# A change to a kernel

A Trainium2 kernel in raw Bass. Each change is traced through the code before it is run; then its result is given, and at the end why.

## The inputs

From the reference program:

~~~python
D_MODEL = 1024
BATCH = 1
SEQ = 512
DEPTH = 2
GRID_W = 64
Q_BLOCK = 128
ROPE_THETA = 10000.0
EPS = 1e-6
GQA_HEADS = 8
GQA_KV_HEADS = 2
GQA_GROUP = GQA_HEADS // GQA_KV_HEADS
GQA_HEAD_DIM = 64
GQA_WIDTH = GQA_HEADS * GQA_HEAD_DIM
GQA_KV_WIDTH = GQA_KV_HEADS * GQA_HEAD_DIM
MLA_HEADS = 8
MLA_Q_RANK = 256
MLA_KV_RANK = 128
MLA_NOPE_DIM = 64
MLA_ROPE_DIM = 32
MLA_V_DIM = 64
MLA_QK_DIM = MLA_NOPE_DIM + MLA_ROPE_DIM
MLA_WIDTH = MLA_HEADS * MLA_V_DIM
MIX_WIDTH = GQA_WIDTH + MLA_WIDTH
IN_SIZES = (GQA_WIDTH, GQA_KV_WIDTH, GQA_KV_WIDTH, MLA_Q_RANK, MLA_KV_RANK + MLA_ROPE_DIM)
IN_WIDTH = sum(IN_SIZES)
IN_OFFSETS = tuple(int(v) for v in np.cumsum(IN_SIZES)[:-1])
MEM_TOKENS = 256
MEM_HEADS = 4
MEM_HEAD_DIM = 128
MEM_WIDTH = MEM_HEADS * MEM_HEAD_DIM
N_EXPERTS = 16
EXPERT_FF = 512
EC_CAPACITY_FACTOR = 2
CTX_LEN = 256
N_GROUPS = 4
GROUP_W = D_MODEL // N_GROUPS
HEAD_DIM = 64
N_HEADS = GROUP_W // HEAD_DIM
NA_WIN_ROWS = 8
NA_WIN_COLS = 16
def setup_inputs(seed=0):
    out = dict(first_inputs(seed))
    for name, value in second_inputs(seed + 1).items():
        if name != "x":
            out[name + "_2"] = value
    return out
def setup_inputs(seed=0):
    import zlib
    import numpy as np
    out = dict(_drawn_inputs(seed))
    spreads = {}
    factors = {'gqa_q_norm': 3.982,
     'gqa_k_norm': 3.686,
     'mla_q_norm': 3.524,
     'out_norm_gqa': 2.927,
     'out_norm_mla': 3.155,
     'ln_mem': 8.0,
     'ln_mem_kv': 8.0,
     'ln_ffn': 3.695,
     'ln_final': 2.809,
     'norm1_g_2': 7.996,
     'norm2_g_2': 4.569,
     'na_rpb_2': 41.251,
     'sgu_ln_g_2': 8.0,
     'sgu_ln_b_2': 8.0,
     'sgu_b_2': 8.0,
     'diff_lq1_2': 8.0,
     'diff_lk1_2': 8.0,
     'diff_lq2_2': 8.0,
     'diff_lk2_2': 8.0,
     'diff_subln_g_2': 64.0,
     'final_g_2': 9.061}
    for name, (base, spread) in spreads.items():
        noise = np.random.default_rng([zlib.crc32(name.encode()), seed]).standard_normal(out[name].shape)
        drawn = base * np.exp(spread * noise) if base else spread * noise
        out[name] = __import__('jax').numpy.asarray(drawn.astype(out[name].dtype))
    for name, factor in factors.items():
        out[name] = (out[name] * factor).astype(out[name].dtype)
    return out
~~~

## The kernel

This version passes the check below. Parts that the changes do not touch are left out, as marked.

~~~python
import math
from contextlib import ExitStack
import numpy as np
import concourse.bass as bass
from concourse import mybir
from concourse.alu_op_type import AluOpType as ALU
F32 = mybir.dt.float32
F32R = mybir.dt.float32r
ACT = mybir.ActivationFunctionType
AX = mybir.AxisListType.X
ADD, MUL, SUB, MAX = ALU.add, ALU.mult, ALU.subtract, ALU.max
P = 128
D = 1024
KD = D // P
T = 512
TB = T // P
# ... lines 17 to 19 left out
HQ = 8
NOPE, ROPE = 64, 32
QK = NOPE + ROPE
EXPERTS, CAP, FF = 16, 64, 512
# ... lines 24 to 26 left out
GRID = 64
ROWS = T // GRID
# ... lines 29 to 34 left out
WINDOW = (0, 8, 24, 32)
WIDE = 32 * ROWS
# ... lines 37 to 63 left out
def constants():
# ... lines 65 to 83 left out
    def angles(dim, base=10000.0):
        axis = dim // 2
        inv = (f(base) ** (-np.arange(0, axis, 2, dtype=f) / f(axis))).astype(f)
        return np.concatenate([row[:, None] * inv, col[:, None] * inv], 1).astype(f)
    ag, am = angles(64), angles(32)
    tabs = np.zeros((P, 6, T), f)
    tabs[:, 0] = np.cos(ag).T[np.arange(P) % 32]
# ... lines 91 to 98 stand in the diff
    tabs[:, 5] = np.sin(am).T[pick]
    def dft(n):
        a = 2.0 * np.pi * ((np.arange(n)[:, None] * np.arange(n)[None, :]) % n) / n
        return np.cos(a), np.sin(a)
    def rows(a):
# ... lines 104 to 114 left out
    qc, kc = np.arange(GRID)[:, None], np.arange(GRID)[None, :]
# ... lines 116 to 119 left out
    slots = np.tile(np.arange(CAP, dtype=f), (P, 1))
    misc = np.concatenate([mask, slots], 1)
    return {"k_mats": mats, "k_tabs": tabs.reshape(P, -1), "k_fourier": fourier, "k_misc": np.ascontiguousarray(misc)}
def spans(n, width):
    return [(c, min(c + width, n)) for c in range(0, n, width)]
HEAD_ORDER = [h for j in range(4) for h in (j, 4 + j)]
# ... lines 126 to 132 stand in the diff
    "w_kv_b": [((0, 128), (0, 1024))],
    "w_q_b": [((0, 256), (0, 1024))],
    "w_o": [(ROWS_ALL, c) for c in spans(1024, 256)],
# ... lines 136 to 156 left out
    lead, (rows, cols) = a.shape[:-2], a.shape[-2:]
# ... lines 158 to 167 left out
        self.known, self.sems, self.at = known, sems, {}
    def put(self, key, value):
        assert key not in self.at, key
        self.at[key] = value
    def after(self, key):
        sem, value = self.known[key] if self.known is not None else ("tensor_step", 1)
        return self.sems[sem], value
class Done:
    def __init__(self, steps, name):
        self.steps, self.name, self.count = steps, name, 0
    def __call__(self, *keys):
        self.count += 1
        for key in keys:
# ... lines 181 to 190 left out
        self.steps, self.name, self.slots, self.n, self.owner, self.former = steps, name, slots, 0, {}, None
    def take(self, key):
        slot = self.n % len(self.slots)
        self.n += 1
        self.former = self.free(self.owner[slot]) if slot in self.owner else None
        self.owner[slot] = key
        self.steps.put(("slot", self.name, key), slot)
        return self.slots[slot]
# ... lines 199 to 206 left out
    def get(self, key):
        known = self.steps.known
        return self.slots[0 if known is None else known[("slot", self.name, key)]]
# ... lines 210 to 212 left out
    def free(self, key):
        return ("free", self.name, key)
def build(nc, A, known):
    ctx = ExitStack()
    with ctx:
        def sem(name):
            return ctx.enter_context(nc.semaphore(name))
# ... lines 220 to 222 left out
        after = st.after
# ... lines 224 to 238 left out
        def sb(name, n, dtype=F32, stack=ctx):
            return stack.enter_context(nc.sbuf_tensor(name, [P, n], dtype))
# ... lines 241 to 252 left out
        def rounded(name, at, n):
            with ExitStack() as place:
                if at:
                    sb(f"below_{name}", at, stack=place)
                return sb(name, n, F32R, stack=place)
# ... lines 258 to 271 left out
        class Carve:
            def __init__(self, at=0):
                self.at = at
            def __call__(self, *dims):
                n = int(np.prod(dims))
                self.at += n
                assert self.at <= ARENA, (self.at, ARENA)
                return self.shaped(arena[:, self.at - n:self.at], dims)
            def shaped(self, a, dims):
                if len(dims) == 2:
                    a = a.rearrange("p (a b) -> p a b", a=dims[0])
                elif len(dims) == 3:
                    a = a.rearrange("p (a b c) -> p a b c", a=dims[0], b=dims[1])
                return a
            def rounded(self, name, *dims):
                at = self.at
                self(*dims)
                return self.shaped(rounded(name, at, self.at - at)[:, :], dims)
            def ring(self, name, n, *dims):
                return Ring(st, name, [self(*dims) for _ in range(n)])
        PB = Ring(st, "PB", banks[0:6])
        PB.pairs = [p[:, :] for p in pairs[0:3]]
        PO = Ring(st, "PO", banks[6:8])
        W = Ring(st, "W", [w[:, :] for w in weights])
# ... lines 296 to 386 left out
        dims_of = {key: dims for key, _, dims in chunks}
        load_order = [key for key, _, _ in chunks]
        WF = lambda key: ("free", "W", key)
# ... lines 390 to 396 stand in the diff
                  dict(feat=1, wave=2, w_u=(0, 3), w_sv=(1, 4), w_out0=(2, 3), w_nq=(0, 4), w_nk=(2, 3), w_s=1, w_nv=(0, 4), w_out2=(1, 3),
                       w_dv=(2, 4), w_dq=(0, 3), w_dk=(1, 4), w_out1=(2, 3), w_out3=(0, 4))]
# ... lines 399 to 423 left out
        for n, key in enumerate(load_order):
# ... lines 425 to 466 left out
        for l in range(L):
            t = f".mix{l}"
            c = Carve()
            b = dict(TAB=c(4, T), H=c(KD, T))
            b["HL"] = Carve(4 * T).rounded(f"mix_low{l}", KD, T)
# ... lines 472 to 482 stand in the diff
            b = dict(V=c(2, 512), KT=c(4, CT), H=c(KD, T), QT=c(4, T), MR=c(KD, CT), MNH=c.rounded(f"mem_high{l}", KD, CT))
            b.update(HL=Carve(4 * T).rounded(f"mem_tokens_low{l}", KD, T), MNL=Carve(16 * T).rounded(f"mem_low{l}", KD, CT))
            c = Carve(26 * T)
            b.update(HH=c.rounded(f"mem_tokens_high{l}", KD, T), O=c(4, T), OH=c.rounded(f"mem_out_high{l}", 4, T),
# ... lines 487 to 517 left out
        for l in range(L):
# ... lines 519 to 542 left out
            b["STAGE"] = nc.dram_tensor(f"na_stage{l}", (T, 256), F32, kind="Internal").ap()
# ... lines 544 to 554 left out
            b["STAGE"] = [nc.dram_tensor(f"df_stage{l}_{j}", (4, P, T + CT), F32, kind="Internal").ap() for j in range(2)]
# ... lines 556 to 568 left out
        def blocks_of(kind, l, pairs, n):
            return [(kind, l, j, q) for j in pairs for q in range(n)]
# ... lines 571 to 578 stand in the diff
            return [u for j in range(2) for u in units("d", l, [j], TB) + (units("dc", l, [j], 2) if l == 0 else [])]
        DF_LAG = 2
        def df_ends(u):
            return u[4] == 1 and u[3] == (TB if u[0] == "d" else 2) - 1
# ... lines 583 to 585 left out
        def df_okey(u):
            return ("o" + u[0], u[1], u[2])
        block = ctx.enter_context(nc.Block())
# ... lines 589 to 597 left out
        def _(eng):
            for i in range(4):
                eng.dma_start(X[:, 2 * i:2 * i + 2, :], A["x"].rearrange("(k p) t -> p k t", p=P)[:, 2 * i:2 * i + 2, :]).then_inc(small["xin", i], 16)
            def stack(l, j):
                S, n = B["df", l], T + CT if l == 0 else T
                to = S["STAGE"][j]
                for i in range(2):
                    eng.wait_ge(*after(("dkh", l, j, i)))
                eng.dma_start(to[0], S["KH"][:, j, :].bitcast(F32)).then_inc(staged_sem[j], 16)
                for i in range(2):
                    eng.wait_ge(*after(("dkl", l, j, i)))
                eng.dma_start(to[1], S["KL"][:, j, :].bitcast(F32)).then_inc(staged_sem[j], 16)
                eng.wait_ge(*after(("dql", l, j)))
                eng.dma_start(to[2, :, 0:n], S["QH"][:, j, 0:n].bitcast(F32)).then_inc(staged_sem[j], 16)
                eng.dma_start(to[3, :, 0:n], S["QL"][:, j, 0:n].bitcast(F32)).then_inc(staged_sem[j], 16)
# ... lines 613 to 616 left out
                for r in range(2):
                    for s in range(2):
                        rows = slice(64 * r + 32 * s, 64 * r + 32 * s + 32)
                        eng.dma_start(S["KS"][j][rows, :, :].bitcast(F32), by_row[s]).then_inc(stacked_sem[j], 16)
                        eng.dma_start(S["QS"][j][rows, :, 0:n].bitcast(F32), by_row[2 + r][:, :, 0:n]).then_inc(stacked_sem[j], 16)
# ... lines 622 to 632 left out
        def _(eng):
            done = Done(st, "tensor_step")
            meet = done.meet
            def weight(key):
                assert key in slot_of and key not in used, key
                used.append(key)
                eng.wait_ge(*after(("w", key)))
                return as_dims(weights[slot_of[key]], dims_of[key])
            def weight_parts(key, ready="split"):
                assert key in slot_of and key not in used, key
                used.append(key)
                eng.wait_ge(*after((ready, key)))
                return [as_dims(a, dims_of[key]) for a in parts_of(key)]
# ... lines 646 to 673 left out
            def tile3(key, lhs, rhs, n=T, free=(), needs=()):
                o = PB.take(key)[:, 0:n]
                if PB.former:
                    eng.wait_ge(*after(PB.former))
                for k, ((ah, al), (bh, bl)) in enumerate(zip(lhs, rhs)):
                    if needs:
                        eng.wait_ge(*after(needs[k]))
                    mm(o, ah, bh, k == 0, False)
                    mm(o, ah, bl, False, False)
                    i = mm(o, al, bh, False, k == len(lhs) - 1)
                i.then_inc(*done(("out", key), *free))
# ... lines 685 to 687 left out
            def tile(key, lhs, rhs, n=T, rows=P, free=(), ring=PB, needs=()):
                o = ring.take(key)[0:rows, 0:n]
                if ring.former:
                    eng.wait_ge(*after(ring.former))
                for k, (a, b) in enumerate(zip(lhs, rhs)):
                    if needs:
                        eng.wait_ge(*after(needs[k]))
                    i = mm(o, a, b, k == 0, k == len(lhs) - 1)
                i.then_inc(*done(("out", key), *free))
# ... lines 697 to 768 left out
            def values(us, S, V, blocks, okey, first, last, q):
# ... lines 770 to 778 left out
                rows = P // n
# ... lines 780 to 788 left out
            def shares(okey, S, nq, heads):
                eng.wait_ge(*after(("rs", okey)))
                o = take_bank(("rb", okey))
                r = S["RS"].get(okey)
                rows = P // heads
                for q in range(nq):
                    for h in range(heads):
                        i = mm(o[rows * h:rows * h + rows, q * P:(q + 1) * P], r[:, q * heads + h:q * heads + h + 1].broadcast_to([P, rows]), mat("ident"))
                i.then_inc(*done(("out", ("rb", okey)), S["RS"].free(okey)))
# ... lines 798 to 815 left out
            for l in range(L):
# ... lines 817 to 826 left out
                wcur = [None]
# ... lines 828 to 852 left out
                def gqa_score(pu):
                    _, _, j, q = pu
# ... lines 855 to 858 left out
                    for n, (a, b) in enumerate(((high, high), (high, low), (low, high))):
                        for h in range(2):
                            r = slice(64 * h, 64 * h + 64)
                            i = mm(o[h], a[r, 1 + j, q * P:q * P + P], b[r, 0, :], n == 0, n == 2)
                            if n == 2:
# ... lines 864 to 884 stand in the diff
                        w = wcur[0] = weight_parts(("w_in", l, 4))
                        tile3(("ckv", l), halves(w, 0), HP)
                    if i == 2:
                        norm_sums(("ckv", l), S, range(1), 1, "one128")
                        tile3(("kr", l), halves(wcur[0], 1), HP, free=(WF(("w_in", l, 4)),))
# ... lines 890 to 901 stand in the diff
                              lambda pu: (gqa_score if pu[0] == "g" else mla_score)(pu),
                              lambda u, c: (S["VG"][:, c, 64 * u[4]:64 * u[4] + 64] if u[0] == "g"
                                            else S["VM"][:, c, 64 * (2 * u[2] + u[4]):64 * (2 * u[2] + u[4]) + 64]),
# ... lines 905 to 919 left out
                for m in range(4):
                    if m % 2 == 0:
                        w = weight_parts(("w_mkv", l, m // 2))
                    tile3(("mk", l, m), halves(w, m % 2), MP, CT,
                          needs=[("mnl", l, k) for k in range(KD)] if m == 0 else (), free=(WF(("w_mkv", l, m // 2)),) if m % 2 else ())
# ... lines 925 to 939 left out
                def mem_score(pu):
                    _, _, j, q = pu
                    eng.wait_ge(*after(("mqc", l, j)))
                    eng.wait_ge(*after(("mkc", l, j)))
                    tile(("S", pu + (0,)), [S["QT"][:, j, q * P:q * P + P]], [S["KT"][:, j, :]], n=CT)
# ... lines 945 to 1119 left out
            for l in range(L):
# ... lines 1121 to 1246 left out
                def na_score(pu):
                    kind, _, j, q = pu
                    at = q * P + (0 if kind == "n" else T)
                    keys = slice(ROWS * WINDOW[q], ROWS * WINDOW[q] + WIDE)
                    products = (("QH", "KH"), ("QH", "KL"), ("QL", "KH"))
                    o = [take_bank(("S", u)) for u in heads_of(pu)]
                    rows = [slice(64 * h, 64 * h + 64) for h in range(2)]
# ... lines 1254 to 1277 left out
                def df_score(u, half):
                    kind, _, j, q, h = u
# ... lines 1280 to 1366 left out
                for n, (kind, s, i) in enumerate(ff_chunks()):
# ... lines 1368 to 1399 left out
                    else:
                        hid = S["HID"].get((l, s))
                        for m in range(4 * i, 4 * i + 4):
                            c = slice(P * (m % 4), P * (m % 4) + P)
                            for part, cols, N, tag in parts:
# ... lines 1405 to 1407 left out
                                tile3(("f2" + part, l, s, m), [(wh[:, k, c], wl[:, k, c]) for k in range(4)],
                                      [(hid[:, k, cols], hid[:, 4 + k, cols]) for k in range(4)], N,
                                      free=((WF(key),) if end else ()) + ((S["HID"].free((l, s)),) if end and i else ()),
                                      needs=[("hid", l, s, k) for k in range(4)] if m == 0 else ())
# ... lines 1412 to 1425 left out
        def _(eng):
# ... lines 1427 to 1451 left out
            def copy(dst, key, src, *keys, ring=PB, **k):
                eng.wait_ge(*after(("out", key)))
                act(dst, src, **k).then_inc(*done(ring.free(key), *keys))
# ... lines 1455 to 1479 left out
            def shares(okey, S, nq):
                b = S["RB"].take(okey)
                if S["RB"].former:
                    eng.wait_ge(*after(S["RB"].former))
                copy(b[:, 0:nq * P], ("rb", okey), PB.get(("rb", okey))[:, 0:nq * P], ("rbc", okey))
# ... lines 1485 to 1494 left out
            def split_high(key):
                eng.wait_ge(*after(("w", key)))
                if high_former[key]:
                    eng.wait_ge(*after(high_former[key]))
                act(parts_of(key)[0], raw_of(key)).then_inc(*done(("high", key)))
            def round_tiles(dst, src, needs, keys):
                for k, (a, b) in enumerate(zip(dst, src)):
                    eng.wait_ge(*after(needs(k)))
                    act(a, b).then_inc(*done(keys(k)))
# ... lines 1504 to 1511 left out
            for l in range(L):
# ... lines 1513 to 1519 left out
                def high(t):
                    eng.wait_ge(*after(("rope", l, t)))
                    act(S["H5R"][:, t, :], S["TA"].get(("g", l, t))).then_inc(*done(("high5", l, t)))
# ... lines 1523 to 1525 left out
                for t in range(5):
# ... lines 1527 to 1530 left out
                    if t in (1, 3):
                        split_high(("w_in", l, 3 + t // 2))
                    if t >= 2:
# ... lines 1534 to 1540 stand in the diff
                    eng.wait_ge(*after(("out", ("cq", l, j))))
                squares(("cq", l), S, [PB.get(("cq", l, j)) for j in range(2)])
                high(4)
                def mla_prep(h):
                    q = S["QM"].take((l, h))
# ... lines 1546 to 1558 stand in the diff
                def out_squares(n, br):
                    squares((br, l), S, [H[:, n * 4 + j, :] for j in range(4)], needs=lambda j: (br + "c", l, j))
                def mix_between(i):
# ... lines 1562 to 1565 left out
                    if i == 2:
                        root(("ckv", l), S)
# ... lines 1568 to 1583 stand in the diff
                out_squares(1, "om")
                M = B["mem", l]
# ... lines 1586 to 1602 left out
                eng.wait_ge(*after(("qmr", l, HQ - 1)))
# ... lines 1604 to 1749 left out
            for l in range(L):
# ... lines 1751 to 1839 left out
                keys = [k for j in range(2) for k in ([(("su", l, j), T)] + ([(("su", l, j, "c"), CT)] if both else []))]
# ... lines 1841 to 2062 left out
        def _(eng):
# ... lines 2064 to 2098 left out
            def apply(tag, S, src, dst, gains, names, n=T, ring=PO, frees=()):
                y = rstd(tag, S, ring, n)
                for k in range(len(src)):
                    keys = names(k) + ((S["Y"].free(tag),) if k == len(src) - 1 else ()) + (tuple(frees[k]) if frees else ())
# ... lines 2103 to 2109 left out
                    eng.tensor_reduce(s[:, 0:1], PB.get(("S", u))[:, 0:n], AX, MAX, negate=True).then_inc(*done(("nb", u)))
# ... lines 2111 to 2120 left out
            def shares(okey, S, us):
                for u in us:
                    eng.wait_ge(*after(("e", u)))
                r = S["RS"].get(okey)[:, 0:4 if okey[0] in ("onc", "odc", "ox") else 8]
                eng.reciprocal(r, r).then_inc(*done(("rs", okey)))
# ... lines 2126 to 2149 left out
            def split_low(key):
                eng.wait_ge(*after(("high", key)))
                high, low = parts_of(key)
                tt(low, raw_of(key), high, SUB).then_inc(*done(("split", key)))
# ... lines 2154 to 2157 left out
            def add_x(stage, m, key):
                eng.wait_ge(*after(("out", key)))
                tt(X[:, m, :], X[:, m, :], PB.get(key), ADD).then_inc(*done(PB.free(key), ("x", stage, m)))
            for l in range(L):
                S = B["mix", l]
                H, tag = S["H"], ("mix", l)
                if l == 0:
                    a = S["AC"].get(tag)
                    for k in range(1, summed_first(tag)):
# ... lines 2167 to 2169 left out
                        tt(a, a, squares_of(tag, S).get((tag, k)), ADD).then_inc(*done(squares_of(tag, S).free((tag, k)), *((("summed", tag),) if k == summed_first(tag) - 1 else ())))
# ... lines 2171 to 2181 left out
                def gqa_norm(t):
                    q = S["QN"].take(("g", l, t))
                    if S["QN"].former:
                        eng.wait_ge(*after(S["QN"].former))
                    apply(("g", l, t), S, [PB.get(("raw", l, t))], [q], lambda k: v1("gqa_q" if t else "gqa_k", l), lambda k: (("qn", l, t),),
                          frees=[(PB.free(("raw", l, t)),)])
                def gqa_rope(t):
# ... lines 2189 to 2191 left out
                    tt(S["TBB"], PO.get(key), S["TAB"][:, 1, :], MUL).then_inc(*done(PO.free(key)))
                    eng.wait_ge(vector_step, done.count)
                    eng.wait_ge(*after(("ta", ("g", l, t))))
                    tt(a, a, S["TBB"], ADD).then_inc(*done(("rope", l, t), S["QN"].free(("g", l, t))))
                    eng.wait_ge(vector_step, done.count)
                def low(t):
                    eng.wait_ge(*after(("high5", l, t)))
                    tt(S["L5R"][:, t, :], S["TA"].get(("g", l, t)), S["H5R"][:, t, :], SUB).then_inc(*done(("low", l, t), S["TA"].free(("g", l, t))))
                for t in range(5):
                    gqa_norm(t)
                    if t in (2, 4):
                        split_low(("w_in", l, 2 + t // 2))
                    if t:
                        gqa_rope(t - 1)
# ... lines 2206 to 2224 stand in the diff
                def out_norm(n, br):
                    t = [H[:, 4 * n + j, :] for j in range(4)]
                    apply((br, l), S, t, t, lambda k: v1("out_g" if n == 0 else "out_m", l, k), lambda k: (("on", l, 4 * n + k),))
                def mix_between(i):
# ... lines 2229 to 2234 left out
                    if i == 4:
                        eng.wait_ge(*after(("krc", l)))
                        tt(S["TBB"][R, :], K[E, :], S["TAB"][E, 3, :], MUL).then_inc(*done())
                        tt(K[R, :], K[R, :], S["TAB"][R, 2, :], MUL).then_inc(*done())
# ... lines 2239 to 2252 stand in the diff
                out_norm(1, "om")
                out_low(1)
# ... lines 2255 to 2293 left out
                eng.tensor_reduce(S["RAW"], PO.get(("lg", l)).rearrange("p (c g e) -> p c e g", c=TB, g=4)[:, :, 0:EXPERTS + 1, :], AX, ADD).then_inc(*done(PO.free(("lg", l)), ("raw", l)))
# ... lines 2295 to 2314 left out
                E = slice(0, EXPERTS)
# ... lines 2316 to 2419 left out
            def mod_norm(n, l, S, H, both, parts=None, then=None):
                for r in range(2 if both else 1):
# ... lines 2422 to 2424 left out
                    R = B["df", l] if tag[0] == "n2x" else S
# ... lines 2426 to 2449 left out
            for l in range(L):
# ... lines 2451 to 2531 left out
                keys = []
# ... lines 2533 to 2620 left out
                            eng.tensor_reduce(s[:, 0:1], PB.get(("S", u))[:, 0:CT], AX, MAX, negate=True).then_inc(*done(("nb", u)))
                            continue
                        eng.wait_ge(*after(("bl", u)))
                        eng.tensor_tensor_reduce(p, PB.get(("S", u)), S["BM"].get(u), -1.0, 3.0e38, ADD, ALU.min,
                                                 s[:, 0:1]).then_inc(*done(PB.free(("S", u)), S["BM"].free(u), ("nb", u)))
# ... lines 2626 to 2633 left out
                def df_rope(n, j):
# ... lines 2635 to 2639 left out
                    keys = (("dqc", l, j, 0), S["TA"].free((l, n, j))) if n == "dq" else (("drope", l, n, j),)
# ... lines 2641 to 2657 left out
                def df_join(u):
                    n = T + CT if u[0] == "d" else CT
                    s, at = S["ST"].get(u), 2 * u[3] + u[4]
                    eng.wait_ge(*after(("e", u, 1)))
                    eng.reciprocal(s[:, 3:4], s[:, 2:3]).then_inc(*done())
                    eng.wait_ge(vector_step, done.count)
                    stt(s[:, 4:5], s[:, 3:4], S["RS"].get(df_okey(u))[:, at:at + 1], LAM[l][:, 4:5], MUL, MUL).then_inc(*done())
                    eng.wait_ge(vector_step, done.count)
                    p, q = S["PR"].get((u, 0))[:, 0:n], S["PR"].get((u, 1))[:, 0:n]
                    stt(p, q, s[:, 4:5], p, MUL, ADD).then_inc(*done(("p", u), S["ST"].free(u), S["PR"].free((u, 1))))
                def df_post(j, i):
# ... lines 2669 to 2674 left out
                    stt(n, ring.get(("ms", tag))[:, 0:(T, CT)[i]], EPS, n, ADD, MUL).then_inc(*done(ring.free(("ms", tag)), ("stepped", tag)))
                def df_gain(j, i):
# ... lines 2677 to 2679 left out
                    stt(y, n, 1.5, y, ADD, MUL).then_inc(*done())
# ... lines 2681 to 2695 left out
                for i in range(len(us) + DF_LAG + 2):
                    if i == df_post_at(l)[0, 1] + 3:
                        branch_low(3, [0])
                    if i == len(us) + 1:
# ... lines 2700 to 2705 stand in the diff
                        if n and i == n + 1 + j and side <= both:
# ... lines 2707 to 2717 stand in the diff
                        out_scaled(df_okey(u), S, (T, CT)[c], S["YG"][:, u[2], (slice(0, T), slice(T, T + CT))[c]], ("od2", l, u[2], c))
                if both:
                    branch_low(3, [1], [0])
                    split_low(("ff1", l, 0, 0))
# ... lines 2722 to 2741 left out
                for n, (kind, s, i) in enumerate(order):
# ... lines 2743 to 2747 left out
                    if kind == "ff1":
                        for m in range(2 * i, 2 * i + 2):
# ... lines 2750 to 2752 left out
                            tt(hid[:, 4 + m, 0:N], t[:, 0:N], hid[:, m, 0:N], SUB).then_inc(*done(("hid", l, s, m), S["RT"].free((l, s, m))))
                        continue
                    for m in range(4 * i, 4 * i + 4):
                        key = ("f2", l, s, m)
                        eng.wait_ge(*after(("out", key)))
                        stt(X[:, m, :], PB.get(key), ADA[l][:, 40 + m, 0:1], X[:, m, :], MUL, ADD).then_inc(*done(PB.free(key), *((("x", ("ff", l), m),) if s == SLABS - 1 else ())))
                        if both and not (s == SLABS - 1 and i):
                            key = ("f2c", l, s, m)
                            eng.wait_ge(*after(("out", key)))
                            stt(C[:, m, :], PB.get(key)[:, 0:CT], ADA[l][:, 40 + m, 1:2], C[:, m, :], MUL, ADD).then_inc(*done(PB.free(key), *((("c", ("ff", l), m),) if s == SLABS - 1 else ())))
# ... lines 2763 to 2765 left out
                def add_context(ms):
                    for m in ms:
                        key = ("f2c", 0, SLABS - 1, m)
                        eng.wait_ge(*after(("out", key)))
                        stt(C[:, m, :], PB.get(key)[:, 0:CT], ADA[0][:, 40 + m, 1:2], C[:, m, :], MUL, ADD).then_inc(*done(PB.free(key), ("c", ("ff", 0), m)))
# ... lines 2771 to 2776 left out
        def _(eng):
# ... lines 2778 to 2781 left out
            def cosine(key, rkey, S, tab_c, rows=P, ring="QR"):
                eng.wait_ge(*after(key))
                a = S["TA"].take(rkey)[0:rows, :]
                if S["TA"].former:
                    eng.wait_ge(*after(S["TA"].former))
                eng.tensor_tensor(a, S[ring].get(rkey)[0:rows, :], tab_c[0:rows, :], MUL).then_inc(*done(("ta", rkey)))
                eng.wait_ge(pool_step, done.count)
            def add_square(S, tag, n, k):
# ... lines 2790 to 2794 left out
                eng.tensor_tensor(a, a, squares_of(tag, S).get((tag, k))[:, 0:n], ADD).then_inc(*done(squares_of(tag, S).free((tag, k)), *((("summed", tag),) if last else ())))
# ... lines 2796 to 2800 left out
            def context_low(l):
                S, cols = B["four", l], slice(T, T + CT)
                for k in range(KD):
                    eng.wait_ge(*after(("hs", ("n1c", l), k)))
                    eng.tensor_tensor(S["HT"][:, k, cols], S["H"][:, k, cols], S["HI"][:, k, cols], SUB).then_inc(*done(("h2", ("n1c", l), k)))
            for l in range(L):
# ... lines 2807 to 2809 left out
                eng.dma_start(S["TAB"], A["k_tabs"].rearrange("p (a t) -> p a t", a=6)[:, 0:4, :]).then_inc(small[("tab1", l)], 16)
                eng.wait_ge(*after(("tab1", l)))
# ... lines 2812 to 2823 stand in the diff
                add_squares(S, [(("mn", l), CT)])
                add_squares(S, [(("mem", l), T)])
# ... lines 2826 to 2832 left out
                for c in range(TB):
                    for kh in range(2):
                        cols = slice(512 * kh, 512 * kh + 512)
                        eng.wait_ge(*after(("hnc", l, c, kh)))
                        eng.tensor_tensor(S["HNL"][:, c, cols], S["HN"][:, c, cols], S["HNH"][:, c, cols], SUB).then_inc(*done(("hnl", l, c, kh)))
# ... lines 2838 to 2847 left out
            for l in range(L):
# ... lines 2849 to 2864 left out
                for n, u in enumerate(units("n", l, range(2), TB)):
                    _, _, j, q, h = u
# ... lines 2867 to 2936 left out
WEIGHTS = ["w_in", "w_q_b", "w_kv_b", "w_o", "w_mem_q", "w_mem_kv", "w_mem_o", "w_router", "w_gate", "w_up", "w_down",
           "ada_w_2", "w_in_2", "w_out_2", "w_ff1_2", "w_ff2_2"]
def kernel(**inputs):
    import concourse.bacc as bacc
# ... lines 2941 to 2946 stand in the diff
    laid["w_router"][:, D:, EXPERTS] = 1.0 / D
    arrays = {n: in_blocks(n, laid[n] if n in laid else v[n]) for n in WEIGHTS}
# ... lines 2949 to 2963 left out
    _, steps = program(None)
# ... lines 2965 to 2968 left out
~~~

## The check

Each version is built for the chip and then run in the instruction-level simulator with its race detector on. The run must end, and the outputs must be finite and agree with the reference within bounds. A version can fail by a data race, a semaphore race, a deadlock, NaN or inf, wrong values, a read of memory that it has not written, or a refusal by the build. The simulator fills memory that was never written with NaN and refuses most reads of bytes that still belong to an earlier tile.

## Change 1, to the kernel above

~~~diff
--- before.py
+++ after.py
@@ -91,8 +91,10 @@
     tabs[:, 1] = np.sin(ag).T[np.arange(P) % 32]
     tabs[:, 2] = 1.0
     tabs[64:96, 2] = np.cos(am).T[np.arange(32) % 16]
-    tabs[96:112, 3] = -np.sin(am).T
-    tabs[112:128, 3] = np.sin(am).T
+    tabs[32:64, 2] = tabs[64:96, 2]
+    for b in (0, 96):
+        tabs[b:b + 16, 3] = -np.sin(am).T
+        tabs[b + 16:b + 32, 3] = np.sin(am).T
     p = np.arange(P)
     pick = ((p // 16) % 2) * 8 + p % 8
     tabs[:, 4] = np.cos(am).T[pick]
@@ -126,7 +128,10 @@
 HEAD_ROWS = np.concatenate([np.arange(64 * h, 64 * h + 64) for h in HEAD_ORDER])
 SWAPPED = np.concatenate([np.arange(16, 32), np.arange(16)])
 IN_COLS = np.concatenate([np.arange(512, 640), HEAD_ROWS, np.arange(640, 1184), 1152 + SWAPPED])
-QB_COLS = np.concatenate([np.concatenate([np.arange(QK * h, QK * h + QK), QK * h + NOPE + SWAPPED]) for h in range(HQ)])
+QB_COLS = np.concatenate([np.concatenate([np.arange(QK * h, QK * h + QK), QK * h + NOPE + SWAPPED] if h % 2 == 0 else
+                                         [QK * h + NOPE + SWAPPED, np.arange(QK * h + NOPE, QK * h + QK), np.arange(QK * h, QK * h + NOPE)])
+                          for h in range(HQ)])
+KVB_COLS = np.concatenate([np.arange(P * h + NOPE * z, P * h + NOPE * z + NOPE) for z in range(2) for h in range(HQ)])
 ROWS_ALL = (0, D)
 CUTS = {
     "w_in": [(ROWS_ALL, c) for c in spans(1280, 256)],
@@ -390,7 +395,7 @@
         HIGH_SLOTS = (5, 6, 7)
         LOADED = [i for i in range(NW) if i not in HIGH_SLOTS]
         BLOCK_LOADED, BLOCK_HIGH = (0, 1, 2), (3, 4)
-        is_split = lambda key: key[0] in ("w_in", "w_o", "w_mkv", "w_mq", "w_mo", "ff1", "ff2") + IN_BLOCK
+        is_split = lambda key: key[0] in ("w_in", "w_kv_b", "w_q_b", "w_o", "w_mkv", "w_mq", "w_mo", "ff1", "ff2") + IN_BLOCK
         IN_BLOCK = ("w_four", "w_u", "w_sv", "w_nq", "w_nk", "w_nv", "w_dv", "w_dq", "w_dk", "w_out")
         PLACES = [dict(feat=1, wave=2, w_u=(0, 3), w_sv=(1, 4), w_out0=(0, 3), w_nq=(1, 4), w_nk=(0, 3), w_s=2, w_nv=(1, 4), w_out2=(0, 3),
                        w_dv=(1, 4), w_dq=(2, 3), w_dk=(0, 4), w_out1=(1, 3), w_out3=(2, 4)),
@@ -472,11 +477,17 @@
             b["HH"] = Carve(26 * T).rounded(f"mix_high{l}", KD, T)
             b["OH"] = Carve(12 * T).rounded(f"out_high_g{l}", 4, T), Carve(26 * T).rounded(f"out_high_m{l}", 4, T)
             b["H5R"], b["L5R"] = c.rounded(f"gqa_high{l}", 5, T), c.rounded(f"gqa_low{l}", 5, T)
-            b.update(VG=c(TB, P), CQ=c(2, T), CKV=c(T), QM=c.ring("QM" + t, 4, T), KM=c.ring("KM" + t, 4, T), VM=c(TB, 512), KR=c(T),
+            b.update(VG=c(TB, P), CQ=c(2, T), CKV=c(T), QM=c.ring("QM" + t, 4, T), KM=c(4, T), VM=c(TB, 512), KR=c(T),
                      QN=c.ring("QN" + t, 2, T), TA=c.ring("TA" + t, 2, T), TBB=c(T))
             b.update(common(c, t))
             b.update(paired(c, t, T, 4, (2, 2)))
             b["SQW"] = Ring(st, "SQW" + t, [b["H"][:, k, :] for k in range(KD)])
+            b["CKH"], b["CQH"] = Carve(9 * T).rounded(f"latent_key_high{l}", T), Carve(10 * T).rounded(f"latent_query_high{l}", 2, T)
+            b["CQL"], b["CKL"] = Carve(23 * T).rounded(f"latent_query_low{l}", 2, T), Carve(25 * T).rounded(f"latent_key_low{l}", T)
+            b["QML"], b["KML"] = Carve(26 * T).rounded(f"mla_query_low{l}", 4, T), Carve(30 * T).rounded(f"mla_key_low{l}", 4, T)
+            b["KMH"] = Carve(39 * T).rounded(f"mla_key_high{l}", 4, T)
+            spare = [b["L5R"][:, i, :] for i in range(1, 5)] + [Carve(at * T).rounded(f"mla_query_high{l}_{at}", T) for at in (22, 38)]
+            b["QMH"] = [spare[i] for i in (0, 1, 2, 3, 4, 5, 2, 3)]
             B["mix", l] = b
             t = f".mem{l}"
             c = Carve()
@@ -571,8 +582,16 @@
         def heads_of(pu):
             return [pu + (h,) for h in range(1 if pu[0] == "x" else 2)]
         NG = 4 * TB
-        VM_AT = 4
-        PREP_AT = [NG - 4, NG - 2] + [NG + 4 * j + 2 * h for j in range(3) for h in range(2)]
+        VM_AT = 6
+        PREP_AT = {NG - 7: (0,), NG - 5: (1,), NG - 3: (2,), NG - 1: (3,), NG + 4: (4, 5), NG + 8: (6, 7)}
+        MIX_SPLITS = {6: ("w_q_b",), 10: ("w_o", 0), NG + 11: ("w_o", 1), NG + 14: ("w_o", 2)}
+        def mix_split(i, l):
+            name, *block = MIX_SPLITS[i]
+            return (name, l, *block)
+        def rope_rows(h):
+            return slice(64, 96) if h % 2 == 0 else slice(32, 64)
+        def nope_rows(h):
+            return slice(0, 64) if h % 2 == 0 else slice(64, 128)
         def na_blocks(l):
             return blocks_of("n", l, range(2), TB) + (blocks_of("nc", l, range(2), 2) if l == 0 else [])
         def df_units(l):
@@ -864,21 +883,27 @@
                                 i.then_inc(*done(("out", ("S", pu + (h,)))))
                 def mla_prep(h):
                     if h == 0:
-                        wcur[:] = [weight(("w_q_b", l)), wcur[1]]
-                    wq, wkv = wcur
-                    eng.wait_ge(*after(("cqn", l)))
-                    tile(("qm", l, h), [wq[:, k, P * h:P * h + P] for k in range(2)], [S["CQ"][:, k, :] for k in range(2)],
-                         free=(WF(("w_q_b", l)),) if h == HQ - 1 else ())
-                    eng.wait_ge(*after(("ckvn", l)))
-                    tile(("km", l, h), [wkv[:, P * h:P * h + NOPE]], [S["CKV"]], rows=NOPE,
-                         free=(WF(("w_kv_b", l)),) if h == HQ - 1 else ())
+                        wcur[:] = [weight_parts(("w_q_b", l)), wcur[1]]
+                    (qh, ql), (kh, kl) = wcur
+                    at = slice(P * h, P * h + P)
+                    tile3(("qm", l, h), [(qh[:, k, at], ql[:, k, at]) for k in range(2)], [(S["CQH"][:, k, :], S["CQL"][:, k, :]) for k in range(2)],
+                          free=(WF(("w_q_b", l)),) if h == HQ - 1 else (), needs=[("cql", l, k) for k in range(2)])
+                    if h % 2 == 0:
+                        at = slice(NOPE * h, NOPE * h + P)
+                        tile3(("km", l, h // 2), [(kh[:, at], kl[:, at])], [(S["CKH"], S["CKL"])],
+                              free=(WF(("w_kv_b", l)),) if h == HQ - 2 else (), needs=[("ckvl", l)])
                 def mla_score(pu):
                     _, _, j, q = pu
+                    at = slice(q * P, q * P + P)
                     for u in heads_of(pu):
                         h = 2 * j + u[4]
-                        eng.wait_ge(*after(("qmr", l, h)))
-                        tile(("S", u), [S["QM"].get((l, h))[0:QK, q * P:q * P + P]], [S["KM"].get((l, h))[0:QK, :]],
-                             free=(S["QM"].free((l, h)), S["KM"].free((l, h))) if q == TB - 1 else ())
+                        eng.wait_ge(*after(("kmr", l, h % 4)))
+                        eng.wait_ge(*after(("kml", l, h)))
+                        eng.wait_ge(*after(("qml", l, h)))
+                        r = slice(0, QK if h % 2 == 0 else P)
+                        query = S["QMH"][h][r, at], S["QML"][r, h % 4, at]
+                        keys = S["KMH"][r, h % 4, :], S["KML"][r, h % 4, :]
+                        tile3(("S", u), [query], [keys], free=(S["QM"].free((l, h)), ("keys_dead", l, h)) if q == TB - 1 else ())
                 def mix_between(i):
                     if i == 1:
                         norm_sums(("cq", l), S, range(2), 2, "one256")
@@ -890,12 +915,12 @@
                     if VM_AT <= i < VM_AT + TB:
                         c = i - VM_AT
                         if c == 0:
-                            eng.wait_ge(*after(("ckvn", l)))
-                            wcur.append(weight(("w_kv_b", l)))
-                        wkv = wcur[1]
-                        tile(("vm", l, c), [S["CKV"][:, c * P:c * P + P]], [wkv.rearrange("p (h x) -> p h x", x=P)[:, :, NOPE:P]])
-                    if i in PREP_AT:
-                        mla_prep(PREP_AT.index(i))
+                            wcur.append(weight_parts(("w_kv_b", l)))
+                        kh, kl = wcur[1]
+                        at = slice(c * P, c * P + P)
+                        tile3(("vm", l, c), [(S["CKH"][:, at], S["CKL"][:, at])], [(kh[:, 512:1024], kl[:, 512:1024])], needs=[("ckvl", l)])
+                    for h in PREP_AT.get(i, ()):
+                        mla_prep(h)
                     if i == NG + 6:
                         norm_sums(("og", l), S, range(4), 4, "one512")
                 attend_blocks(blocks_of("g", l, range(4), TB) + blocks_of("m", l, range(4), TB), S,
@@ -1534,7 +1559,7 @@
                         high(t - 2)
                 copy(S["KR"], ("vt", l), PB.get(("vt", l)), ("vtc", l))
                 root(("g", l, 4), S)
-                split_high(("w_o", l, 0))
+                split_high(("w_kv_b", l))
                 high(3)
                 copy(S["VG"], ("vg", l), PB.get(("vg", l)).rearrange("p (c v) -> p c v", c=TB), ("vgc", l))
                 for j in range(2):
@@ -1546,13 +1571,25 @@
                     if S["QM"].former:
                         eng.wait_ge(*after(S["QM"].former))
                     copy(q, ("qm", l, h), PB.get(("qm", l, h)), ("qr", l, h), scale=QK ** -0.5)
-                    m = S["KM"].take((l, h))
-                    if S["KM"].former:
-                        eng.wait_ge(*after(S["KM"].former))
-                    copy(m[0:NOPE, :], ("km", l, h), PB.get(("km", l, h))[0:NOPE, :])
-                    eng.wait_ge(*after(("ks", l)))
-                    act(m[64:96, :], S["KR"][64:96, :]).then_inc(*done(("kmr", l, h)))
-                    eng.wait_ge(scalar_step, done.count)
+                    if h % 2 == 0:
+                        eng.wait_ge(*after(("out", ("km", l, h // 2))))
+                        for z in (h, h + 1):
+                            if z >= 4:
+                                eng.wait_ge(*after(("keys_dead", l, z - 4)))
+                            r = nope_rows(z)
+                            act(S["KMH"][r, z % 4, :], PB.get(("km", l, h // 2))[r, :]).then_inc(*done(("kmh", l, z)))
+                def mla_high(h):
+                    eng.wait_ge(*after(("qmr", l, h)))
+                    if h < 4:
+                        eng.wait_ge(*after(("out", ("S", ("g", l, h, TB - 1, 1)))))
+                    elif h == 4:
+                        eng.wait_ge(*after(("out", ("og", l, 3))))
+                    elif h == 5:
+                        for z in range(4):
+                            eng.wait_ge(*after(("kmr", l, z)))
+                    else:
+                        eng.wait_ge(*after(("keys_dead", l, h - 4)))
+                    act(S["QMH"][h], S["QM"].get((l, h))).then_inc(*done(("qmh", l, h)))
                 def round_outputs(n):
                     round_tiles([S["OH"][n][:, j, :] for j in range(4)], [H[:, 4 * n + j, :] for j in range(4)],
                                 lambda j: ("on", l, 4 * n + j), lambda j: ("onh", l, 4 * n + j))
@@ -1568,16 +1605,28 @@
                         copy(S["KR"][64:128, :], ("kr", l), PB.get(("kr", l))[64:128, :], ("krc", l))
                     if VM_AT <= i < VM_AT + TB:
                         copy(S["VM"][:, i - VM_AT, :], ("vm", l, i - VM_AT), PB.get(("vm", l, i - VM_AT)))
-                    if i in PREP_AT:
-                        mla_prep(PREP_AT.index(i))
+                    if i == 3:
+                        eng.wait_ge(*after(("ckvn", l)))
+                        act(S["CKH"], S["CKV"]).then_inc(*done(("ckvh", l)))
+                    if i == 4:
+                        for k in range(2):
+                            act(S["CQH"][:, k, :], S["CQ"][:, k, :]).then_inc(*done(("cqh", l, k)))
+                    if i == 5:
+                        eng.wait_ge(*after(("ks", l)))
+                        for z in range(4):
+                            act(S["KMH"][rope_rows(z), z, :], S["KR"][64:96, :]).then_inc(*done(("krh", l, z)))
+                    for h in PREP_AT.get(i - 2, ()):
+                        mla_high(h)
+                    for h in PREP_AT.get(i, ()):
+                        mla_prep(h)
                     if i == NG + 4:
                         out_squares(0, "og")
                     if i == NG + 7:
                         root(("og", l), S)
                     if i == NG + 9:
                         round_outputs(0)
-                    if i in (6, 10):
-                        split_high(("w_o", l, (i - 2) // 4))
+                    if i in MIX_SPLITS:
+                        split_high(mix_split(i, l))
                 okey = lambda pu: ("o" + pu[0], l, pu[2])
                 attend_blocks(blocks_of("g", l, range(4), TB) + blocks_of("m", l, range(4), TB), S, lambda pu: exps(pu, S, T, okey), lambda pu: TB,
                               okey, lambda pu: TB, mix_between)
@@ -2206,19 +2255,28 @@
                     if t >= 2:
                         low(t - 2)
                 gqa_rope(4)
-                split_low(("w_o", l, 0))
+                split_low(("w_kv_b", l))
                 low(3)
                 low(4)
                 R, E, K = slice(64, 96), slice(96, 128), S["KR"]
                 def mla_rope(h):
-                    q = S["QM"].get((l, h))
+                    q, to = S["QM"].get((l, h)), rope_rows(h)
+                    swapped = slice(96, 128) if h % 2 == 0 else slice(0, 32)
                     eng.wait_ge(*after(("qr", l, h)))
-                    tt(S["TBB"][R, :], q[E, :], S["TAB"][E, 3, :], MUL).then_inc(*done())
+                    tt(S["TBB"][to, :], q[swapped, :], S["TAB"][swapped, 3, :], MUL).then_inc(*done())
                     eng.wait_ge(vector_step, done.count)
                     eng.wait_ge(*after(("qc", l, h)))
-                    eng.wait_ge(*after(("kmr", l, h)))
-                    tt(q[R, :], q[R, :], S["TBB"][R, :], ADD).then_inc(*done(("qmr", l, h)))
+                    tt(q[to, :], q[to, :], S["TBB"][to, :], ADD).then_inc(*done(("qmr", l, h)))
                     eng.wait_ge(vector_step, done.count)
+                def keys_low(h):
+                    key = ("km", l, h // 2)
+                    for z in (h, h + 1):
+                        r = nope_rows(z)
+                        eng.wait_ge(*after(("kmh", l, z)))
+                        tt(S["KML"][r, z % 4, :], PB.get(key)[r, :], S["KMH"][r, z % 4, :], SUB).then_inc(*done(("kml", l, z), *((PB.free(key),) if z % 2 else ())))
+                def mla_low(h):
+                    eng.wait_ge(*after(("qmh", l, h)))
+                    tt(S["QML"][:, h % 4, :], S["QM"].get((l, h)), S["QMH"][h], SUB).then_inc(*done(("qml", l, h)))
                 def out_low(n):
                     low_tiles([S["HL"][:, 4 * n + j, :] for j in range(4)], [H[:, 4 * n + j, :] for j in range(4)], [S["OH"][n][:, j, :] for j in range(4)],
                               lambda j: ("onh", l, 4 * n + j), lambda j: ("onl", l, 4 * n + j))
@@ -2239,14 +2297,31 @@
                         eng.wait_ge(vector_step, done.count)
                         tt(K[R, :], K[R, :], S["TBB"][R, :], ADD).then_inc(*done(("ks", l)))
                         eng.wait_ge(vector_step, done.count)
-                    if i - 1 in PREP_AT:
-                        mla_rope(PREP_AT.index(i - 1))
+                    if i == 5:
+                        eng.wait_ge(*after(("ckvh", l)))
+                        tt(S["CKL"], S["CKV"], S["CKH"], SUB).then_inc(*done(("ckvl", l)))
+                        for z in (1, 3):
+                            eng.memset(S["KML"][0:32, z, :].bitcast(F32), 0.0).then_inc(*done())
+                            eng.memset(S["KMH"][0:32, z, :].bitcast(F32), 0.0).then_inc(*done())
+                    if i == 6:
+                        for k in range(2):
+                            eng.wait_ge(*after(("cqh", l, k)))
+                            tt(S["CQL"][:, k, :], S["CQ"][:, k, :], S["CQH"][:, k, :], SUB).then_inc(*done(("cql", l, k)))
+                        for z in range(4):
+                            eng.wait_ge(*after(("krh", l, z)))
+                            tt(S["KML"][rope_rows(z), z, :], K[R, :], S["KMH"][R, 0, :], SUB).then_inc(*done(("kmr", l, z)))
+                    for h in PREP_AT.get(i - 3, ()):
+                        mla_low(h)
+                    for h in PREP_AT.get(i - 1, ()):
+                        mla_rope(h)
+                        if h % 2 == 0:
+                            keys_low(h)
                     if i == NG + 8:
                         out_norm(0, "og")
                     if i == NG + 10:
                         out_low(0)
-                    if i in (7, 11):
-                        split_low(("w_o", l, (i - 3) // 4))
+                    if i - 1 in MIX_SPLITS:
+                        split_low(mix_split(i - 1, l))
                 okey = lambda pu: ("o" + pu[0], l, pu[2])
                 attend_blocks(blocks_of("g", l, range(4), TB) + blocks_of("m", l, range(4), TB), S, lambda pu: tops(pu, S, T), lambda pu: TB, okey, lambda pu: TB,
                               lambda pu: (H[:, (0 if pu[0] == "g" else 4) + pu[2], :], ("o" + pu[0] + "c", l, pu[2])), mix_between)
@@ -2700,6 +2775,11 @@
                         split_low(("w_out", l, 3))
                     if i < len(us):
                         df_top(us[i], 0)
+                    if 1 <= i <= len(us):
+                        u = us[i - 1]
+                        df_join(u)
+                        if df_ends(u):
+                            shares(df_okey(u), S, [])
                     for (j, side), n in df_post_at(l).items():
                         if n and i == n + j and side <= both:
                             df_post(j, side)
@@ -2707,11 +2787,6 @@
                             df_gain(j, side)
                     if i < len(us):
                         df_top(us[i], 1)
-                    if 1 <= i <= len(us):
-                        u = us[i - 1]
-                        df_join(u)
-                        if df_ends(u):
-                            shares(df_okey(u), S, [])
                     if DF_LAG + 1 < i and df_ends(us[i - DF_LAG - 2]):
                         u = us[i - DF_LAG - 2]
                         c = int(u[0] == "dc")
@@ -2812,12 +2887,13 @@
                 for t in range(5):
                     cosine(("qn", l, t), ("g", l, t), S, S["TAB"][:, 0, :], ring="QN")
                 for h in range(HQ):
-                    q = S["QM"].get((l, h))[64:96, :]
+                    r = rope_rows(h)
+                    q = S["QM"].get((l, h))[r, :]
                     eng.wait_ge(*after(("qr", l, h)))
-                    eng.tensor_tensor(q, q, S["TAB"][64:96, 2, :], MUL).then_inc(*done(("qc", l, h)))
+                    eng.tensor_tensor(q, q, S["TAB"][r, 2, :], MUL).then_inc(*done(("qc", l, h)))
                     eng.wait_ge(pool_step, done.count)
-                    if h == 2:
-                        eng.wait_ge(*after(("out", ("S", ("g", l, 3, TB - 1, 1)))))
+                    if h == 4:
+                        eng.wait_ge(*after(("out", ("S", ("m", l, 0, TB - 1, 1)))))
                         eng.dma_start(B["mem", l]["MR"], A["mem"].rearrange("(k p) t -> p k t", p=P)).then_inc(small[("mem", l)], 16)
                     if h == 4:
                         add_squares(S, [(("og", l), T)])
@@ -2941,6 +3017,7 @@
     from concourse.bass_utils import run_bass_kernel_spmd as run
     v = {n: np.asarray(a) for n, a in inputs.items()}
     laid = {"w_in": np.concatenate([v["w_in"][..., IN_COLS[:1152]], np.zeros((L, D, 64), np.float32), v["w_in"][..., IN_COLS[1152:]]], -1), "w_q_b": v["w_q_b"][..., QB_COLS],
+            "w_kv_b": v["w_kv_b"][..., KVB_COLS],
             "w_o": np.concatenate([v["w_o"][:, HEAD_ROWS], v["w_o"][:, 512:]], 1)}
     laid["w_router"] = np.zeros((L, D + P, 32), np.float32)
     laid["w_router"][:, :D, :EXPERTS] = v["w_router"]
~~~

### Trace

1. The hunks, in order.
- `tabs`: slot 2 gains rows 32:64, slot 3 gains rows 0:32.
- `QB_COLS`: odd heads become swapped, rope, nope. `KVB_COLS`: all nope columns, then all value columns.
- `is_split`: adds `w_kv_b` and `w_q_b`.
- Mix carve: `KM` stops being a ring. New float32r aliases `CKH` 9T, `CQH` 10T:12T, `CQL` 23T:25T, `CKL` 25T, `QML` 26T:30T, `KML` 30T:34T, `KMH` 39T:43T. `QMH` takes `L5R[1..4]`, 22T and 38T.
- Schedule: `VM_AT` 6, new `PREP_AT`, `MIX_SPLITS`, row helpers.
- Tensor: `mla_prep`, `mla_score` and `vm` use `tile3`.
- Scalar: split order, `KMH`, `QMH`, `CKH`, `CQH` writes.
- Vector: lows, memsets, `keys_low`, `mla_low`, and `df_join` moved earlier.
- Pool: rope rows, and the `MR` load moved to h == 4.
- Host: `w_kv_b` laid out.

2. Arena map, in units of T = 512 columns. `TAB` 0:4, `H` 4:12, `H5R` 12:17, `L5R` 17:22, `VG` 22, `CQ` 23:25, `CKV` 25, `QM` 26:30, `KM` 30:34, `VM` 34:38, `KR` 38. `KMH` 39:43 covers the rings `QN` 39:41 and `TA` 41:43. `HH` 26:34 lies under `QML` and `KML`. The lows `CKL`, `CQL` and `QML` are written in place over `CKV`, `CQ` and `QM`. `QML[:, h % 4]` matches the `QM` slot, since heads are taken in order 0 to 7. Every alias lies inside space already carved, so nothing grows.

3. Layouts. Odd query rows are 0:32 swapped, 32:64 rope and 64:128 nope. The odd key slot has 0:32 zero, 32:64 rope and 64:128 nope. For h = 0, `km` reads columns 0:128, which hold the nope parts of heads 0 and 1 and match `nope_rows`. For h = 6 it reads 384:512. Values at 512:1024 are head-major, as `VM[:, c, 64 * (2 * u[2] + u[4])...]` expects. Odd heads contract 128 rows, and the swapped rows meet zeros. Even heads read 0:96 only. The arithmetic agrees with the old form.

4. Start partitions on VectorE. The Trainium skill, "VectorE: DVE Perf Modes", says the back end refuses a `tensor_tensor` whose SBUF inputs start at different partitions. `q[swapped]` and `TAB[swapped]` both start at 0 or both at 96. `K[R]` and `KMH[R, 0]` both start at 64. `keys_low` has one PSUM input and one SBUF input. Each instruction meets that rule.

5. Are the latent highs read after their writers? `CKH` waits on `ckvn`. The `CQH` copy at i == 4 has no wait of its own, although the old tensor code waited on `("cqn", l)`. It is covered if vector raises `cqn` before `ckvn` on the one counting semaphore. Lines 2229 to 2234 decide this and are left out. `CKH` and `CQH` sit on `H` slots 5 to 7. GQA outputs use slots 0 to 3. MLA output j = 1 (slot 5) follows scores of heads 2 and 3, and `vm` and the preps of heads 4 and 5 come earlier on tensor. The prep of heads 6 and 7 at i = NG + 8 = 24 reads `CQH` in slots 6 and 7. Those slots are written for j = 2 and 3, whose blocks are numbers 24 to 31. `CKH` in slot 5 is the tight one. Block j = 1 ends at number 23, and `km` for h = 6 reads `CKH` at i = 24. Whether the output write to slot 5 trails that read depends on the lag in `attend_blocks`, which is left out. A write that waits for the tensor values of block 23, when those are issued after `mix_between(24)`, is ordered. The question stays open.

6. Memsets at vector i == 5. `KML[0:32, z]` lies on `HH`, whose last tensor read is `tile3(("kr", l), ..., HP)`. Vector waited on `krc` at i == 4, which scalar raises after `("out", kr)`. That chain closes it. `KMH[0:32, 1]` is `QN` slot 1 and `KMH[0:32, 3]` is `TA` slot 1. Their last readers are the GQA rope steps. Vector waited on `ta` and `high5` for each t, and `low(4)` is its own earlier instruction, completed by the self-wait after `ks`. The scalar `krh` writes wait on `ks`, which follows `low(4)` on the vector count. These overlaps are ordered.

7. Is the memset operand accepted? It writes `.bitcast(F32)` into bytes that `mla_score` then feeds to a matmul as float32r (`KMH[r]`, `KML[r]` with r = 0:128 for odd h). Every other printed engine write into a `rounded` tensor carries float32r itself. The exceptions are the DMAs into `KS[j]...bitcast(F32)` and `QS[j]...bitcast(F32)`, which are not engine writes. The Trainium skill does not say whether an fp32 engine write may feed a float32r matmul. The same holds for the in-place pairs, where `CKV` (fp32) and `CKL` (float32r) share bytes under different names. A refusal is possible and cannot be shown from the printed lines.

8. Who covers the zero rows and rope rows? Tensor waits on `("kmr", l, h % 4)`, raised at vector i == 6, after the memsets on the same count. Heads 4 to 7 reuse these rows, and only the nope rows are rewritten. Scalar waits on `keys_dead` z − 4 before writing `KMH`. `keys_low` waits on `kmh` before writing `KML`, so it inherits that order.

9. `QMH` slots. Head 0 overwrites `L5R[1]` at scalar i = 11, after `("out", S g 0 last)`. Head 3 does so at i = 17, after block 15. Head 4 takes `VG` at i = 22, after `("out", og 3)`. Head 5 takes `KR` after all four `kmr`. The scalar's own `krh` reads precede those through the `krh` waits. Heads 6 and 7 take `L5R[3]` and `L5R[4]` after `keys_dead` 2 and 3. Each reuse has a line that closes it.

10. Deadlock? The prep of heads 4 and 5 at i = 20 needs `QM` and keys freed by block 19, whose scores run earlier on tensor. The highs come at 22 and the lows at 23, and scores of block 24 wait on `qml` 4. This completes if tensor issues the score of block 24 no earlier than the values that scalar step 22 needs. Heads 6 and 7 have prep 24, high 26, low 27 and score 28, the same spacing. `PB` has six slots. A double prep takes three banks (`qm`, `km`, `qm`), and `km` is freed at vector i + 1 after `kmh`. The printed waits show no cycle. The ring pressure and the split weight-slot order (`w_kv_b`, `w_q_b`, `w_o` 0 to 2) rest on left-out lines.

11. `MR` load. The mem carve is `V` 0:2, `KT` 2:4, `H` 4:12, `QT` 12:16, `MR` 16:20. `MR` covers `H5R[4]`, `L5R[0]`, and `L5R[1]` and `L5R[2]`, which are `QMH` 0 and 1. The new wait is the last score of m block j = 0, head 1, which follows head 0 and all GQA scores. Heads 2, 3, 6 and 7 use 20T:22T, outside `MR`. The vector `mla_low` reads finished before those scores through `qml`. The load is ordered.

12. `df_join` moved. It waits on `("e", u, 1)` of `us[i - 1]`, whose `df_top(.., 1)` ran in trip i − 1. It now directly follows `df_top(us[i], 0)` and shares no data with it. Its self-waits travel with it. The removed `kmr` wait in `mla_rope` reappears on tensor.

13. Weighing. No printed line shows a fault certain on every schedule. Among the open points are the fp32 memset feeding a float32r matmul at build, the `CQH` read, and `CKH` against output slot 5. The riskiest access that can be traced is the `MR` load over `QMH` 0 and 1, closed by the wait on `("out", ("S", ("m", l, 0, TB - 1, 1)))`. The forecast is a pass, with a build refusal or a race as the main alternatives.

Verdict before the run: it passes the check (chance of passing: 52 in 100).

### Result

The version passed the check. It also gave the right result on a Trainium2 chip.

## Why change 1 passed

A near version read memory that it had not written, or went out of bounds:

~~~text
RuntimeError: Attempt to read data for sbuf tensor mla_key_high0 (id: 63) accessed memory that's potentially conflicting with
  - arena (line 245, 
~~~

From that version to this one:

~~~diff
--- before.py
+++ after.py
@@ -486,5 +486,4 @@
             b["CQL"], b["CKL"] = Carve(23 * T).rounded(f"latent_query_low{l}", 2, T), Carve(25 * T).rounded(f"latent_key_low{l}", T)
             b["QML"], b["KML"] = Carve(26 * T).rounded(f"mla_query_low{l}", 4, T), Carve(30 * T).rounded(f"mla_key_low{l}", 4, T)
-            b["ZERO"] = b["QN"].slots[1], b["TA"].slots[1]
             b["KMH"] = Carve(39 * T).rounded(f"mla_key_high{l}", 4, T)
             spare = [b["L5R"][:, i, :] for i in range(1, 5)] + [Carve(at * T).rounded(f"mla_query_high{l}_{at}", T) for at in (22, 38)]
@@ -2303,6 +2302,6 @@
                         tt(S["CKL"], S["CKV"], S["CKH"], SUB).then_inc(*done(("ckvl", l)))
                         for z in (1, 3):
-                            eng.memset(S["KM"][0:32, z, :], 0.0).then_inc(*done())
-                            eng.memset(S["ZERO"][z // 2][0:32, :], 0.0).then_inc(*done())
+                            eng.memset(S["KML"][0:32, z, :].bitcast(F32), 0.0).then_inc(*done())
+                            eng.memset(S["KMH"][0:32, z, :].bitcast(F32), 0.0).then_inc(*done())
                     if i == 6:
                         for k in range(2):
~~~

The place most likely to break is the zero rows of the odd key slots. For odd h, `mla_score` uses `r = slice(0, QK if h % 2 == 0 else P)`, so it reads rows 0:128 of `S["KMH"]` and `S["KML"]`. Rows 32:64 come from the `krh` and `kmr` writes and rows 64:128 from the `kmh` and `kml` writes. The memsets alone write rows 0:32.

`KMH` at 39T:43T and `KML` at 30T:34T are separate tensors laid over the arena. This version zeroes them under their own names, as in `eng.memset(S["KMH"][0:32, z, :].bitcast(F32), 0.0)`. Tensor waits on `("kmr", l, h % 4)`, which vector raises after the memsets on the same count.

The near version zeroed the same bytes through `S["ZERO"]` (`QN` slot 1 at 40T, `TA` slot 1 at 42T) and `S["KM"]`, which are arena views. Those rows then still belonged to `arena`, and the message names `mla_key_high0` against `arena`. The reader is likely the odd-head score matmul; the message does not name it.

The rule comes from the check and the message: for most reads, this one included, bytes must be written under the tensor that reads them. The near version's addresses and zeros were the same, so a chip would likely read zeros there (not run).

The trace in hindsight. The forecast was right, though partly by a different route. The trace named the `MR` load as the riskiest access. It never stated that rows 0:32 must be written under `KMH` and `KML`, which is what separates this version from the near one. Steps 3, 6 and 8 traced those rows, their order and the `kmr` wait; step 7 doubted only the dtype.

Two sentences are loose. Step 6 calls the GQA rope steps the last readers of both slots; `TA` slot 1 is read last by `high(3)` and `low(3)`, which the `high5` wait and the vector's own count cover. In step 9, head 3 overwrites `L5R[4]`, not `L5R[1]`.

The result settles these doubts. The build and chip accept the `.bitcast(F32)` memset. The race detector raised nothing on the `CQH` copy or on `CKH` against output slot 5. No deadlock occurred. Steps 5 and 10 rested on left-out lines, and step 7 was left open.

To carry over. When a change lays a new tensor over arena bytes and a matmul reads padding rows of it, check that every row read, zero fill included, is first written under that tensor's own name and not through an older view of the same bytes.
